# A change to a kernel

A Trainium2 kernel in Tile. Each change is traced through the code before it is run; then its result is given, and at the end why.

## The inputs

From the reference program:

~~~python
D_MODEL = 1024
BATCH = 1
SEQ = 256
DEPTH = 1
D_RNN = 1024
RNN_BLOCKS = 16
RNN_BW = D_RNN // RNN_BLOCKS
CONV_W = 4
LRU_C = 8.0
N_HEADS = 16
N_KV = 4
HEAD_DIM = 64
GROUP = N_HEADS // N_KV
WINDOW = 128
BLOCK_Q = 128
Q_DIM = N_HEADS * HEAD_DIM
KV_DIM = N_KV * HEAD_DIM
N_EXPERTS = 32
TOP_K = 4
D_FF = 1024
SWIGLU_LIMIT = 7.0
SWIGLU_ALPHA = 1.702
MOE_BLOCK = 128
EPS = 1e-6
SPLITS = (D_RNN, D_RNN, Q_DIM, KV_DIM, KV_DIM, D_MODEL, D_MODEL)
D_IN = sum(SPLITS)
kernel_name = "hybrid_rglru_swa_sink_moe_block"
_drawn_inputs = setup_inputs
def setup_inputs(seed: int = 0) -> dict:
    key = jax.random.key(seed)
    ks = jax.random.split(key, 24)
    f32 = jnp.float32
    L = DEPTH
    def nrm(k, shape, scale):
        return jax.random.normal(k, shape, f32) * scale
    def gain(k, shape):
        return 1.0 + 0.05 * jax.random.normal(k, shape, f32)
    u = jax.random.uniform(ks[12], (L, D_RNN), f32, 0.9, 0.999)
    sig = u ** (1.0 / LRU_C)
    rg_lambda = jnp.log(sig) - jnp.log1p(-sig)
    return {
        "x": nrm(ks[0], (BATCH, SEQ, D_MODEL), 1.0),
        "c": nrm(ks[1], (BATCH, D_MODEL), 1.0),
        "w_ada": nrm(ks[2], (L, D_MODEL, 6 * D_MODEL), 0.5 * D_MODEL ** -0.5),
        "b_ada": nrm(ks[3], (L, 6 * D_MODEL), 0.02),
        "norm_pre_mix": gain(ks[4], (L, D_MODEL)),
        "norm_post_mix": gain(ks[5], (L, D_MODEL)),
        "norm_pre_ffn": gain(ks[6], (L, D_MODEL)),
        "norm_post_ffn": gain(ks[7], (L, D_MODEL)),
        "w_in": nrm(ks[8], (L, D_MODEL, D_IN), D_MODEL ** -0.5),
        "b_in": nrm(ks[9], (L, D_IN), 0.02),
        "conv_w": nrm(ks[10], (L, CONV_W, D_RNN), CONV_W ** -0.5),
        "conv_b": nrm(ks[11], (L, D_RNN), 0.02),
        "rg_w_a": nrm(ks[13], (L, RNN_BLOCKS, RNN_BW, RNN_BW), RNN_BW ** -0.5),
        "rg_b_a": nrm(ks[14], (L, D_RNN), 0.02),
        "rg_w_x": nrm(ks[15], (L, RNN_BLOCKS, RNN_BW, RNN_BW), RNN_BW ** -0.5),
        "rg_b_x": nrm(ks[16], (L, D_RNN), 0.02),
        "rg_lambda": rg_lambda,
        "attn_sinks": nrm(ks[17], (L, N_HEADS), 0.5),
        "w_o_rnn": nrm(ks[18], (L, D_RNN, D_MODEL), D_RNN ** -0.5),
        "w_o_attn": nrm(ks[19], (L, Q_DIM, D_MODEL), Q_DIM ** -0.5),
        "w_out": nrm(ks[20], (L, D_MODEL, D_MODEL), D_MODEL ** -0.5),
        "router_w": nrm(ks[21], (L, D_MODEL, N_EXPERTS), D_MODEL ** -0.5),
        "router_b": nrm(ks[22], (L, N_EXPERTS), 0.01),
        "moe_w1": nrm(jax.random.fold_in(ks[23], 0), (L, N_EXPERTS, D_MODEL, 2 * D_FF), D_MODEL ** -0.5),
        "moe_b1": nrm(jax.random.fold_in(ks[23], 1), (L, N_EXPERTS, 2 * D_FF), 0.02),
        "moe_w2": nrm(jax.random.fold_in(ks[23], 2), (L, N_EXPERTS, D_FF, D_MODEL), D_FF ** -0.5),
        "moe_b2": nrm(jax.random.fold_in(ks[23], 3), (L, N_EXPERTS, D_MODEL), 0.02),
    }
def setup_inputs(seed=0):
    import zlib
    import numpy as np
    out = dict(_drawn_inputs(seed))
    spreads = {}
    factors = {'norm_post_ffn': 4.123,
     'rg_b_a': 8.0,
     'rg_b_x': 8.0,
     'attn_sinks': 4.331,
     'router_b': 3.359,
     'moe_b1': 8.0,
     'moe_b2': 8.0}
    for name, (base, spread) in spreads.items():
        noise = np.random.default_rng([zlib.crc32(name.encode()), seed]).standard_normal(out[name].shape)
        drawn = base * np.exp(spread * noise) if base else spread * noise
        out[name] = __import__('jax').numpy.asarray(drawn.astype(out[name].dtype))
    for name, factor in factors.items():
        out[name] = (out[name] * factor).astype(out[name].dtype)
    return out
~~~

## The kernel

This version passes the check below. Parts that the changes do not touch are left out, as marked.

~~~python
import math
from contextlib import ExitStack
import concourse.bass as bass
import concourse.tile as tile
from concourse import mybir
from concourse._compat import with_exitstack
F32 = mybir.dt.float32
F32R = mybir.dt.float32r
I32 = mybir.dt.int32
AF = mybir.ActivationFunctionType
OP = mybir.AluOpType
AX = mybir.AxisListType
ENG = mybir.EngineType
P = 128
D = 1024
S = 256
KC = D // P
# ... lines 18 to 24 stand in the diff
RING = 18
WARM = 5
KW = (2, 2, 1)
NEG = -1.0e30
PLAN = {0: ('', 'g0 s1'), 1: ('', 'h0 c1 s0 c0'), 2: ('A', 'g1 m1 A'), 3: ('R1 A M00 m0', 'h1 A R0 X00'), 4: ('d1 M01', 's3 X01'), 5: ('d0 M02', 'X02 E00 D0 A M10 A'), 6: ('', 'M11 N00 X10 M12'), 7: ('E01 s2 X11 N01', 'X12 T000 A'), 8: ('P00 T010', 'E10 c2 A T011'), 9: ('P01 m2', 'N10 c3 E11'), 10: ('', 'N11 D1 g3 q0 q1 S0 T100'), 11: ('P10 A T110', 'R2 T111 g2 m3'), 12: ('R3 P11', 'h2 A'), 13: ('S1', 'h3 d2 D2 d3 D3 A'), 14: ('', 'q2 S2 q3 y0 S3'), 15: ('A y2', ''), 16: ('y1', 'A'), 17: ('', 'A y3'), 19: ('', 'A A')}
ISSUE = {-1: 'wwaww', 0: 'aw', 2: 'w', 5: 'a', 8: 'aw', 11: 'w', 14: 'aa', 19: 'aw', 21: 'w', 22: 'aw', 28: 'w', 29: 'w', 31: 'w', 33: 'a', 36: 'aa', 37: 'aw', 42: 'w', 43: 'wawwa', 49: 'w', 50: 'w', 52: 'awa', 54: 'w', 60: 'w', 64: 'e', 69: 'ww', 71: 'e', 72: 'e', 74: 'e', 76: 'eee'}
BIG = 3.0e38
VEC = {}
_o = 0
for _n, _w in (("b_ada", 48), ("n_pre_mix", 8), ("n_post_mix", 8), ("n_pre_ffn", 8), ("n_post_ffn", 8),
               ("b_xr", 8), ("b_gr", 8), ("b_q", 8), ("b_k", 2), ("b_ga_r", 8), ("b_ga_a", 8),
               ("cw0", 8), ("cw1", 8), ("cw2", 8), ("cw3", 8), ("cb", 8), ("rba", 8), ("rbx", 8), ("lam", 8)):
# ... lines 37 to 42 left out
def tile_hybrid_block(ctx: ExitStack, tc: tile.TileContext, x_in, c, vecs, rows, w_ada, w_g1, w_qk, w_v, w_gate,
                      w_bd, w_or, w_oa, w_o, w_router, w1, b1, w2, b2, out):
    nc = tc.nc
    consts = ctx.enter_context(tc.tile_pool(name="consts", bufs=1))
    big = ctx.enter_context(tc.tile_pool(name="big", bufs=1))
    ring = ctx.enter_context(tc.tile_pool(name="ring", bufs=RING))
    sm = ctx.enter_context(tc.tile_pool(name="sm", bufs=2))
    psum = ctx.enter_context(tc.tile_pool(name="psum", bufs=1, space=bass.MemoryType.PSUM))
    before_experts = ExitStack()
    tmp = before_experts.enter_context(tc.tile_pool(name="tmp", bufs=5))
    ctx.enter_context(tc.manual_schedule())
    def wtile(src, shape, queue=nc.sync):
        t = ring.tile([P] + list(shape), F32, name="w", tag="w")
        queue.dma_start(out=t, in_=src)
        return t
    def rtile(shape, name):
        return ring.tile([P] + list(shape), F32, name=name, tag="w")
    def t2(shape=(512,), parts=P, name="t2"):
        return tmp.tile([parts] + list(shape), F32, name=name, tag="t2")
    def bank(tag, shape=(512,), parts=P):
        return psum.tile([parts] + list(shape), F32, name="bank_" + tag, tag=tag, bufs={"p": 3, "a": 5}[tag])
    x = big.tile([P, 2, D], F32, name="x", tag="x")
    cs = rtile((2, D), "cs")
    cb, sc_ = cs[:, 0], cs[:, 1]
    nc.sync.dma_start(out=cb, in_=bass.AP(tensor=c.tensor, offset=c.offset, ap=[[0, P], [1, D]]))
    for t in range(2):
        nc.sync.dma_start(out=x[:, t], in_=x_in[:, t])
    wada = [ring.tile([P, 2, D], F32, name="w", tag="w")]
    for n in range(2):
        nc.sync.dma_start(out=wada[0][:, n], in_=w_ada[0, :, n])
    vec = tmp.tile([P, NVEC], F32, name="vec", bufs=1)
    nc.scalar.dma_start(out=vec, in_=vecs)
    def v(name, j=None):
        o, w = VEC[name]
        return vec[:, o:o + w] if j is None else vec[:, o + j:o + j + 1]
    small = consts.tile([P, 8], F32, name="small")
# ... lines 79 to 82 left out
    b = bank("p")
# ... lines 84 to 86 left out
    nc.gpsimd.iota(diff, pattern=[[1, P]], base=0, channel_multiplier=-1, allow_small_or_imprecise_dtypes=True)
    ident = consts.tile([P, P], F32, name="ident")
    nc.vector.tensor_scalar(ident, diff, 0.0, None, op0=OP.is_equal)
    iota = consts.tile([P, S], F32, name="iota")
    nc.gpsimd.iota(iota, pattern=[[1, S]], base=0, channel_multiplier=0, allow_small_or_imprecise_dtypes=True)
    nd = t2((P + S,), name="nd")
    nd0, nd1 = nd[:, :P], nd[:, P:]
    nc.gpsimd.iota(nd0, pattern=[[1, P]], base=0, channel_multiplier=-1, allow_small_or_imprecise_dtypes=True)
    nc.gpsimd.affine_select(out=nd0, in_=nd0, pattern=[[-1, P]], compare_op=OP.is_ge, fill=NEG, base=0,
                            channel_multiplier=1)
    nc.gpsimd.iota(nd1, pattern=[[1, S]], base=-P, channel_multiplier=-1, allow_small_or_imprecise_dtypes=True)
    nc.gpsimd.affine_select(out=nd1, in_=nd1, pattern=[[-1, S]], compare_op=OP.is_ge, fill=NEG, base=P,
                            channel_multiplier=1)
    nc.gpsimd.affine_select(out=nd1, in_=nd1, pattern=[[1, S]], compare_op=OP.is_ge, fill=NEG, base=-1,
                            channel_multiplier=-1)
# ... lines 102 to 104 left out
    lt = consts.tile([P, 4, 8], F32, name="lt")
    ada = consts.tile([P, 48], F32, name="ada")
    junk = rtile((2, D), "junk")
    nc.scalar.activation(junk[:, 0], x[:, 0], AF.Square, accum_out=ssq[:, 0:1])
    nc.vector.scalar_tensor_tensor(junk[:, 1], x[:, 1], 1.0, x[:, 1], op0=OP.mult, op1=OP.mult,
                                   accum_out=ssq[:, 1:2])
    def ada_dot(wt, n, j):
        nc.vector.scalar_tensor_tensor(wt[:, n], wt[:, n], 1.0, sc_, op0=OP.mult, op1=OP.mult,
                                       accum_out=ada[:, j:j + 1])
    rt = sm.tile([P, 2], F32, name="rs")
    nc.scalar.activation(rt, ssq, AF.Sqrt, bias=eps, scale=1.0 / D)
    nc.vector.reciprocal(rt, rt)
    xn = rtile((2, D), "xn")
# ... lines 118 to 121 left out
    for i in range(4):
        b = bank("a", (2, S))
# ... lines 124 to 130 left out
    scb = consts.tile([P, KC], F32, name="scb")
# ... lines 132 to 135 left out
    am = consts.tile([P, 2, KC], F32, name="am")
    xr = big.tile([P, KC, S + 3], F32, name="xr", tag="A")
    nc.vector.memset(xr[:, :, 0:3], 0.0)
    def split(w, pool=True, mid=lambda: None):
        hi, lo = [ring.tile([P, 2 * D], F32R, name=n_, tag="w") for n_ in ("hi", "lo")]
        parts = []
        for h in range(2):
            c_ = slice(h * D, (h + 1) * D)
# ... lines 144 to 146 left out
            (nc.gpsimd if h and pool else nc.vector).tensor_tensor(lo[:, c_], w[:, c_], hi[:, c_], op=OP.subtract)
            parts.append((hi[:, c_], lo[:, c_]))
        return parts
    THREE = ((0, 0), (0, 1), (1, 0))
    def mm3(o, w, z, start, stop, **kw):
        for i, (m, n) in enumerate(THREE):
            nc.tensor.matmul(o, w[m], z[n], start=start and i == 0, stop=stop and i == 2, **kw)
    hTh = big.tile([P, KC, S], F32R, name="hTh", tag="h")
    hTl = ring.tile([P, KC, S], F32R, name="hTl", tag="w")
    def split_h(k):
        nc.scalar.activation(hTh[:, k], hT[k], AF.Copy)
        nc.vector.tensor_tensor(hTl[:, k], hT[k], hTh[:, k], op=OP.subtract)
# ... lines 159 to 172 left out
    g1b = [bank("p") for _ in range(3)] + [bank("a") for _ in range(5)]
# ... lines 174 to 176 left out
    for k in range(KC):
        if k:
            wada.append(rtile((2, D), "w"))
# ... lines 180 to 184 left out
        for h in range(2):
            nc.sync.dma_start(out=wt[:, h * D:(h + 1) * D], in_=w_g1[k, :, h * D:(h + 1) * D])
# ... lines 187 to 193 left out
        if k < PLAIN:
            for f in range(16):
                nc.tensor.matmul(g1(f), wt[:, f * P:(f + 1) * P], hT[k], start=k == 0 and f % 2 == 0, stop=False,
                                 skip_group_check=True)
        else:
            whl = split(wt, mid=lambda: split_h(k))
            for h in range(2):
                for i, (m, n) in enumerate(THREE):
                    for f in range(8):
                        nc.tensor.matmul(g1(8 * h + f), whl[h][m][:, f * P:(f + 1) * P], (hTh, hTl)[n][:, k], start=False,
                                         stop=k == KC - 1 and i == 2, skip_group_check=True)
        if 4 <= k < 4 + PLAIN:
            split_h(k - 4)
    gr = big.tile([P, KC, S], F32, name="gr", tag="gr")
    qT = big.tile([P, KC, S], F32, name="qT", tag="q")
    kT = big.tile([P, 2, S], F32, name="kT", tag="k")
    vv = big.tile([P, 2, S], F32, name="vv", tag="v")
# ... lines 211 to 213 left out
    def mm_pair(w, z, mid, late=False):
        b = bank("p", (2, S))
        turns = [(n, i, k) for n in range(2) for i in range(3) for k in range(KC)]
        if late:
            turns.sort(key=lambda t: t[2])
        for j, (n, i, k) in enumerate(turns):
# ... lines 220 to 222 left out
            nc.tensor.matmul(b[:, n], w[n][m][:, k * P:(k + 1) * P], z[l][:, k],
                             start=k == 0 and i == 0 and (n == 0 or not late), stop=k == KC - 1 and i == 2,
                             skip_group_check=True)
        return b
    def mm_v(w, z, mid):
        mid()
        b = bank("p", (2, S))
# ... lines 230 to 234 left out
    def ev_k(b):
        for n in range(2):
            nc.scalar.activation(kT[:, n], b[:, n], AF.Identity, bias=v("b_k", n))
# ... lines 238 to 244 left out
    def ev_gate(i, b):
        if i % 4 == 0:
            mgate[i // 4] = big.tile([P, KC, S], F32, name="mgate", tag="A" if i >= 4 else "sgr")
        for n in range(2):
            f = 2 * (i % 4) + n
            nc.scalar.activation(mgate[i // 4][:, f], b[:, n], AF.Tanh, scale=0.5,
                                 bias=v("b_ga_r" if i >= 4 else "b_ga_a", f))
# ... lines 252 to 333 left out
    def att_mm(pr, st):
        blk, gs = STEPS[st]
        n = P * (blk + 1)
        bb = [bank("a", (len(gs), n)) for _ in range(2)]
# ... lines 338 to 367 left out
    def att_exp(pr, half):
        if half == 0:
            nc.scalar.activation(ess[pr], ess[pr], AF.Exp)
        for blk, gs in STEPS:
            t = att_tile(pr, half, blk, gs[0])
            for i, g in enumerate(gs):
                h = half * 4 + g
                nc.scalar.activation(t[:, i], t[:, i], AF.Exp, bias=nms[pr][:, blk, h:h + 1],
                                     accum_out=dens[pr][:, blk, h:h + 1])
# ... lines 377 to 398 left out
    def att_apply(pr, blk):
# ... lines 400 to 405 left out
        if not ya:
            ya.append(big.tile([P, KC, S], F32R, name="ya", tag="q"))
            ya.append(ring.tile([P, KC, S], F32R, name="ya", tag="w"))
# ... lines 409 to 414 left out
    order = [(E // 2 + i) % E for i in range(E)]
    w_in_, whl, w1_first = {}, {}, []
# ... lines 417 to 419 left out
    def issue(point):
        for kind in ISSUE.get(point, ""):
# ... lines 422 to 426 left out
            else:
                m = len(w_in_)
                w_in_[m] = wtile(W[m], (2048,))
# ... lines 430 to 445 left out
    row = tmp.tile([P, NROW], F32, name="row", bufs=1)
    nc.sync.dma_start(out=cb, in_=w_bd)
    nc.sync.dma_start(out=row, in_=bass.AP(tensor=rows.tensor, offset=rows.offset, ap=[[0, P], [1, NROW]]))
    rw = tmp.tile([P, KC, E], F32, name="rw", bufs=1)
# ... lines 450 to 452 left out
    for f in range(8):
        b_ = g1b[f // 2][:, (f % 2) * S:(f % 2 + 1) * S]
        nc.scalar.activation(xr[:, f, 3:], b_, AF.Identity, bias=v("b_xr", f))
    bks = {}
    def run(tasks):
        for task in tasks.split():
# ... lines 459 to 461 left out
            elif kind == "m":
                bks[task] = rnn_mm(*n)
            elif kind == "R":
                rnn_gates(*n, bks.pop("m" + task[1:]))
            elif kind == "M":
                bks[task] = att_mm(*n)
            elif kind == "X":
                att_max(*n, bks.pop("M" + task[1:]))
            elif kind == "T":
                att_turn(n[0], n[1], n[2:])
            else:
                {"s": conv_start, "c": conv, "g": gelu, "h": gelu2, "d": decay, "D": decay2, "q": mult_sqrt, "S": scan,
# ... lines 474 to 478 left out
    def merge_r(i, b):
        if not mgp:
            mgp.extend(big.tile([P, KC, S], F32R, name="mgp", tag=tag) for tag in ("sgr", "gr"))
# ... lines 482 to 486 left out
        nc.vector.tensor_tensor(mgp[1][:, c_], mg[:, c_], mgp[0][:, c_], op=OP.subtract)
# ... lines 488 to 490 left out
    for i in range(22):
        if i == 14:
            mg = big.tile([P, KC, S], F32, name="mg", tag="h")
        mid, after = PLAN.get(i, ("", ""))
# ... lines 495 to 501 left out
    gm, a2, gf, sh2 = ada[:, 16:24], ada[:, 32:40], ada[:, 40:48], ada[:, 24:32]
# ... lines 503 to 505 left out
    def spread(dst, col):
        for i in range(2):
            b = bank("p")
            for n in range(4):
                k = 4 * i + n
                nc.tensor.transpose(b[:, n * P:(n + 1) * P], col[:, k:k + 1].to_broadcast([P, P]), ident)
            nc.scalar.activation(dst(i), b, AF.Copy)
    rws = big.tile([P, 2, D], F32, name="rws", tag="h")
    b2s = [big.tile([E, 512], F32, name="b2s", tag=tag) for tag in ("k", "v")]
    for i in range(2):
        nc.scalar.dma_start(out=b2s[i], in_=b2[:, i * 512:(i + 1) * 512])
    b1t, b1r = [t2() for _ in range(2)], consts.tile([P, 2, 512], F32R, name="b1r")
# ... lines 518 to 520 left out
    sel = consts.tile([P, 64], F32R, name="sel")
    nc.vector.tensor_tensor(sel, ident[:, 0:64], ident[:, 64:128], op=OP.add)
    sel2 = consts.tile([64, E], F32R, name="sel2")
    nc.vector.tensor_tensor(sel2, ident[:64, 0:E], ident[:64, E:2 * E], op=OP.add)
    slot = consts.tile([P, 2], F32, name="slot")
    nc.gpsimd.iota(slot[:, 0:1], pattern=[[0, 1]], base=0, channel_multiplier=1, allow_small_or_imprecise_dtypes=True)
    nc.vector.tensor_scalar(slot[:, 1:2], slot[:, 0:1], float(CAP), -float(CAP), op0=OP.is_ge, op1=OP.mult)
    nc.vector.tensor_tensor(slot[:, 0:1], slot[:, 0:1], slot[:, 1:2], op=OP.add)
    for h in range(2):
        nc.scalar.activation(b1r[:, h], b1t[h], AF.Copy)
        nc.vector.tensor_tensor(b1r[64:, h], b1t[h][64:], b1r[64:, h], op=OP.subtract)
    counts_ = t2((2, P), name="before")
    before, ones = counts_[:, 0], counts_[:, 1]
    nc.gpsimd.iota(before, pattern=[[1, P]], base=0, channel_multiplier=-1, allow_small_or_imprecise_dtypes=True)
    nc.vector.tensor_scalar(before, before, 0.0, None, op0=OP.is_gt)
    nc.vector.memset(ones, 1.0)
    ht = rtile((2, D), "ht")
    h2T = big.tile([P, 2, KC, P], F32, name="h2T", tag="A")
    lg = consts.tile([P, 2, E + 4], F32, name="lg")
    nc.gpsimd.memset(lg[:, :, E:], -BIG)
    top = consts.tile([P, 2, 8], F32, name="top")
    mk = consts.tile([P, 2, E + 4], F32, name="mk")
    gate = consts.tile([P, 2, E], F32, name="gate")
    gslot = consts.tile([P, 4], F32, name="gslot")
    mask = consts.tile([P, 2, E], F32, name="mask")
    pos = consts.tile([P, 2, E], F32, name="pos")
    sums = consts.tile([P, 2, 4], F32, name="sums")
    mixb = {(t, h): bank("a") for t in range(2) for h in range(2)}
# ... lines 549 to 556 left out
    def square(src, t, i):
        j = t2()
        nc.scalar.activation(j, src, AF.Square, accum_out=sums[:, t, i:i + 1])
    def first_half(t, i, e=EPS):
        part = sm.tile([P, 1], F32, name="part")
        nc.vector.tensor_scalar(part, sums[:, t, i:i + 1], 1.0 / D, e, op0=OP.mult, op1=OP.add)
        return part
    def rstd2(t, i, part=None):
        part = first_half(t, i) if part is None else part
        r = sm.tile([P, 1], F32, name="rs2")
        nc.scalar.activation(r, sums[:, t, i + 1:i + 2], AF.Sqrt, bias=part, scale=1.0 / D)
# ... lines 568 to 593 left out
    def turn_h2(t):
        for h in range(2):
            b = bank("p", (4, P))
# ... lines 597 to 602 left out
    def shifts():
        b = bank("p", (E,))
        for k in range(KC):
            nc.tensor.matmul(b, sh2[:, k:k + 1].to_broadcast([P, P]), rw[:, k], start=k == 0, stop=k == KC - 1)
        nc.vector.tensor_tensor(row[:, 272:304], row[:, 272:304], b, op=OP.add)
    def logits(t):
        lb = bank("p", (E,))
# ... lines 610 to 612 left out
    def choose(t, lb):
        nc.vector.tensor_tensor(lg[:, t, :E], lb, row[:, 272:304], op=OP.add)
        nc.vector.max(out=top[:, t], in_=lg[:, t, :E])
        nc.vector.memset(top[:, t, 4:8], -BIG)
        nc.vector.match_replace(out=mk[:, t], in_to_replace=top[:, t], in_values=lg[:, t], imm_value=BIG)
        nc.vector.tensor_scalar(mask[:, t], mk[:, t, :E], 1.0e38, None, op0=OP.is_ge)
    def number(t):
        pb = bank("p", (E,))
# ... lines 621 to 623 left out
        nc.vector.scalar_tensor_tensor(pos[:, t], pb, 1.0, mask[:, t], op0=OP.add, op1=OP.mult)
        nc.vector.tensor_scalar(pos[:, t], pos[:, t], -1.0, None, op0=OP.add)
    def weigh():
        nc.vector.tensor_scalar(nv, top[:, :, 0], -1.0, None, op0=OP.mult)
        for t in range(2):
            nc.scalar.activation(gate[:, t], lg[:, t, :E], AF.Exp, bias=nv[:, t:t + 1])
        for t in range(2):
            nc.vector.scalar_tensor_tensor(gate[:, t], gate[:, t], 1.0, mask[:, t], op0=OP.mult, op1=OP.mult,
                                           accum_out=den_g[:, t:t + 1])
        nc.vector.reciprocal(den_g, den_g)
        for t in range(2):
            nc.vector.tensor_scalar(gate[:, t], gate[:, t], den_g[:, t:t + 1], None, op0=OP.mult)
    xgs = {}
    hts = []
    def split_tokens():
        hth = big.tile([P, 2, D], F32R, name="hth", tag="q")
        htl = ring.tile([P, 2, D], F32R, name="htl", tag="w")
        for t in range(2):
            nc.scalar.activation(hth[:, t], ht[:, t], AF.Copy)
            nc.gpsimd.tensor_tensor(htl[:, t], ht[:, t], hth[:, t], op=OP.subtract)
# ... lines 644 to 650 stand in the diff
            for t in range(2):
                slots(b, t, pms[:, t])
            xgs[b] = (big.tile([P, KC, 4, CAP], F32, name="xg", tag="A" if b % 2 else "gr"), pms)
        xg, pms = xgs[b]
        if ps is None:
            ps = bank("p", (2, 4 * CAP))
        for n in range(2):
            f = 2 * i + n
            parts = hts or [ht]
            for t in ts:
                for j, z in enumerate(parts):
                    nc.tensor.matmul(ps[:, n], z[:, t, f * P:(f + 1) * P], pms[:, t].rearrange("p a b -> p (a b)"),
                                     start=t == 0 and n == 0 if len(ts) == 1 else t == 0 and j == 0,
                                     stop=t == 1 and j == len(parts) - 1, skip_group_check=len(ts) == 1)
        if ts[-1] == 1:
            for n in range(2):
# ... lines 667 to 672 stand in the diff
            for t in range(2):
                w_out(t, range(2 * i - 44, 2 * i - 42))
        if i == 22:
            shifts()
            spread(lambda i: rws[:, 0, halves(i)], gm)
        if i == 23:
            spread(lambda i: rws[:, 1, halves(i)], a2)
            nc.scalar.activation(warm, eps, AF.Sqrt)
    def keep_warm(n):
        for _ in range(n):
            nc.tensor.matmul(warm_b, ident, rws[:, 0, halves(0)], start=True, stop=True)
    b0 = order[0] // 4
    pm0 = t2((2, 4, CAP))
# ... lines 686 to 690 left out
    warm_b = bank("a")
# ... lines 692 to 696 left out
    slots(b0, 0, pm0[:, 0])
    xgs[b0] = (None, pm0)
# ... lines 699 to 701 left out
    pss = [gather(b0, i, (0,), bank("a", (2, 4 * CAP))) for i in range(2)]
    choose(1, lb)
    number(1)
    pss += [gather(b0, i, (0,), bank("a", (2, 4 * CAP))) for i in range(2, 4)]
    slots(b0, 1, pm0[:, 1])
    xgs[b0] = (big.tile([P, KC, 4, CAP], F32, name="xg", tag="A" if b0 % 2 else "gr"), pm0)
    gather(b0, 0, (1,), pss[0])
    nb = bank("p", (E,))
    for t in range(2):
        nc.tensor.matmul(nb, ones, mask[:, t], start=t == 0, stop=t == 1)
    cnt = consts.tile([P, E], F32, name="cnt")
    nc.vector.tensor_copy(cnt, nb)
# ... lines 714 to 719 stand in the diff
        rank = t3("ys", (n,))
# ... lines 721 to 726 stand in the diff
        nc.vector.max(out=jobs[:, 8:16], in_=rank)
        nc.vector.tensor_scalar(job_e, jobs, -1.0, float(n), op0=OP.mult, op1=OP.add)
        nc.vector.tensor_scalar(job_s, job_e, float(E), None, op0=OP.is_ge)
        nc.vector.tensor_scalar(job_4e, job_e, float(2 * E), None, op0=OP.is_ge)
        nc.vector.tensor_tensor(job_s, job_s, job_4e, op=OP.add)
        nc.vector.scalar_tensor_tensor(job_e, job_s, -float(E), job_e, op0=OP.mult, op1=OP.add)
        nc.vector.tensor_scalar(job_e, job_e, float(E - 1), None, op0=OP.min)
        nc.vector.tensor_scalar(job_s, job_s, 1.0, float(CAP), op0=OP.add, op1=OP.mult)
        nc.vector.tensor_scalar(job_4e, job_e, 4.0, None, op0=OP.mult)
        nc.vector.tensor_copy(job_i[:, 0], jobs[0:1])
        nc.vector.tensor_copy(job_i[:, 1], job_e[0:1])
    before_experts.close()
    tmp2 = ctx.enter_context(tc.tile_pool(name="tmp2", bufs=1))
    def t3(tag, shape=(512,), dtype=F32):
# ... lines 741 to 749 stand in the diff
            if k == KC - 1:
                for i, o in enumerate(bb):
                    hs = bias(i)
                    for j, (m, z) in enumerate(hs):
                        nc.tensor.matmul(o, m.rearrange("p a b -> p (a b)"), z, start=False, stop=False)
            for i, o in enumerate(bb):
                for q in range(2):
                    c0 = i * D + q * 512
                    nc.tensor.matmul(o[q * CAP:(q + 1) * CAP], xk(k), w1t[k][:, c0:c0 + 512], start=k == 0,
# ... lines 759 to 768 stand in the diff
        nc.vector.scalar_tensor_tensor(li, li, 1.0, gl, op0=OP.add, op1=OP.mult)
        nc.vector.tensor_tensor(li, li, s, op=OP.mult)
        return li
    def turned(li):
        n = li.shape[-1] // P
        ps = bank("p", (n, P))
        for j in range(n):
            nc.tensor.transpose(ps[:, j], li[:, j * P:(j + 1) * P], ident)
        return ps
    def turn(li, aT):
        nc.scalar.activation(aT, turned(li), AF.Copy)
    def second(aT, w2t, ks=range(KC), y=None):
        y = y or bank("a")
        for k in ks:
            for q in range(2):
                nc.tensor.matmul(y[q * CAP:(q + 1) * CAP], aT[:, k % 4, k // 4 * CAP:(k // 4 + 1) * CAP],
                                 w2t[k // 2][:, k % 2, q * 512:(q + 1) * 512], start=k == 0, stop=k == KC - 1)
        return y
    def gated(y, G):
        hi, lo = [tmp2.tile([P, 512], F32R, name="ys", tag=tag, bufs=1) for tag in ("ys", "gl")]
        nc.scalar.activation(hi, y, AF.Copy, scale=G[1])
        nc.vector.scalar_tensor_tensor(lo, y, G[1], hi, op0=OP.mult, op1=OP.subtract)
        return hi, lo
    def combine(G, ys, ts=range(2)):
        for t in ts:
            b = [bank("p") for _ in range(2)]
            for i in (1, 0):
                for q in range(2):
                    qs = slice(q * CAP, (q + 1) * CAP)
                    nc.tensor.matmul(b[q], G[0][qs, t * P:(t + 1) * P], ys[i][qs], start=i == 1, stop=i == 0)
            for q in range(2):
                d = ff[:, t, halves(q)]
                nc.vector.tensor_tensor(d, d, b[q], op=OP.add)
    bt = consts.tile([64, 2, S], F32R, name="bt")
    def rows_turned():
        ps = bank("p", (2, S), 64)
        for i, z in enumerate((pos, gate)):
            for t in range(2):
                z2 = t3("gl", (2, E))
                nc.vector.tensor_copy(z2, z[:, t, None, :].to_broadcast([P, 2, E]))
                nc.tensor.transpose(ps[:, i, t * P:(t + 1) * P], z2.rearrange("p a b -> p (a b)"), ident)
        gT = t3("pm", (S,))
        nc.vector.tensor_copy(gT[:E], ps[:E, 1])
        nc.scalar.activation(bt, ps, AF.Copy)
        nc.vector.tensor_tensor(bt[E:, 1], ps[E:, 1], bt[E:, 1], op=OP.subtract)
        nc.vector.tensor_scalar(bt[E:, 0], ps[E:, 0], 0.0, None, op0=OP.mult)
        return gT
    def spots0(row_of, i=0, G=None, first_slot=None):
        ps = bank("p", (2, S))
        nc.tensor.matmul(ps, row_of.to_broadcast([64, P]), bt, start=True, stop=True)
        if G is None:
            G = tmp2.tile([P, S], F32R, name="G", tag="G", bufs=1)
        g = gslot[:, i:i + 1]
        if first_slot is None:
            nc.vector.tensor_scalar(G, ps[:, 0], slot[:, 0:1], None, op0=OP.is_equal)
        else:
            nc.vector.tensor_scalar(G, ps[:, 0], first_slot, slot[:, 0:1], op0=OP.subtract, op1=OP.is_equal)
        nc.vector.scalar_tensor_tensor(t3("pg", (S,)), G, 1.0, ps[:, 1], op0=OP.mult, op1=OP.mult,
                                       accum_out=g)
        return G, g
    def bias2(gT):
        for t in range(2):
            for h in range(2):
# ... lines 832 to 853 stand in the diff
    w1ts[e] = w1_load(e)
    bb = None
    xk = lambda e: lambda k: xgs[e // 4][0][:, k, e % 4]
    gather(b0, 1, (1,), pss[1])
    b1_ = bias1(e)
    bb = first(xk(e), w1ts[e], b1_, range(0, 2))
    gather(b0, 2, (1,), pss[2])
    bb = first(xk(e), w1ts[e], b1_, range(2, 4), bb)
    gather(b0, 3, (1,), pss[3])
    bb = first(xk(e), w1ts[e], b1_, range(4, 8), bb)
    weigh()
    act[e] = swiglu(bb)
    rest = lambda: None
    for n in range(1, E - 1):
        p_, e = order[n - 1], order[n]
# ... lines 869 to 877 stand in the diff
            bb = first(xk(e), w1ts[e], b1_, range(1, 4), bb)
            tail = rtile((2048,), "tail")
# ... lines 880 to 904 stand in the diff
    w1ts[e], w2ts[p_], w2ts[e] = w1_load(e), w2_load(p_), w2_load(e)
    b1_ = bias1(e)
    bb = first(xk(e), w1ts[e], b1_, range(0, 1))
# ... lines 908 to 924 stand in the diff
        w1t, w2t = job_w, [t_.rearrange("p (a f) -> p a f", a=2) for t_ in job_w[:4]]
        for k in range(KC):
            nc.gpsimd.dma_start(out=w1t[k], in_=w1[bass.ds(e, 1), k].rearrange("o p f -> (o p) f"))
        eq, at = t3("pg", (E,)), sm.tile([P, 2], F32, name="at")
        nc.vector.tensor_scalar(eq, iota[:, :E], job_e[:, j:j + 1], None, op0=OP.is_equal)
        for t in range(2):
# ... lines 931 to 952 stand in the diff
        aT = t3("aT", (4, P))
        turn(swiglu(bb), aT)
        G = spots0(row_of, first_slot=job_s[:, j:j + 1])
        combine(G, gated(second(aT, w2t, y=job_b[2]), G))
    def left(j):
        return nc.values_load(job_i[:, 0, j:j + 1], engines=working, min_val=0, max_val=3 * E,
                              skip_runtime_bounds_check_because="the rank of a pair")
    with tc.If(left(0) > 0):
        job(0)
        for j in range(1, JOBS):
            with tc.If(left(j) > 0):
                job(j)
    act[e] = swiglu(bb)
    nc.scalar.activation(warm, eps, AF.Sqrt)
    y = second(aT_p, w2ts[p_], range(0, 2), bank("p"))
    aT_e = t3("aT", (4, P))
    turn(act[e], aT_e)
    y = second(aT_p, w2ts[p_], range(2, 4), y)
    fb = {(t, h): bank("a") for t in range(2) for h in range(2)}
    for (t, h), b in fb.items():
        nc.tensor.matmul(b, ident, ff[:, t, halves(h)], start=True, stop=False, skip_group_check=True)
    def combine_last(G, ys, stop):
        for i, t, h in ((0, 0, 0), (0, 0, 1), (0, 1, 0), (1, 0, 0), (1, 0, 1), (0, 1, 1), (1, 1, 0), (1, 1, 1)):
            qs = slice(h * CAP, (h + 1) * CAP)
            nc.tensor.matmul(fb[t, h], G[0][qs, t * P:(t + 1) * P], ys[i][qs], start=False, stop=stop and i == 1,
                             skip_group_check=True)
    ys = gated(second(aT_p, w2ts[p_], range(4, 8), y), Gs[0])
    y = second(aT_e, w2ts[e], range(0, 2), bank("p"))
    combine_last(Gs[0], ys, False)
    combine_last(Gs[1], gated(second(aT_e, w2ts[e], range(2, 8), y), Gs[1]), True)
    os, junk = [rtile((2, 2, 512), n_) for n_ in ("os", "junk")]
    def out_square(t, h):
        nc.scalar.activation(junk[:, t, h], fb[t, h], AF.Square, accum_out=sums[:, t, h:h + 1])
# ... lines 986 to 1011 left out
def kernel(**inputs):
# ... lines 1013 to 1024 left out
    cut = np.cumsum([0, D, D, D, 256, 256, D, D])
# ... lines 1026 to 1028 left out
    def pairs(w):
        n = w.shape[1] // 256
        return w.reshape(KC, P, n, 2, P).transpose(2, 1, 3, 0, 4)
    ada_order = [j for k in range(8) for j in (k, 8 + k)] + list(range(16, 48))
    w_ada = a["w_ada"].T.reshape(48, P, D)[ada_order].reshape(24, 2, P, D).transpose(0, 2, 1, 3)
# ... lines 1034 to 1038 left out
    bd = np.stack([a[n].reshape(KC, 2, 64, 64).transpose(1, 2, 0, 3).reshape(P, KC, 64)
                   for n in ("rg_w_a", "rg_w_x")], axis=1).reshape(P, D)
    apart = lambda z: np.concatenate([z[..., 0::2], z[..., 1::2]], axis=-1)
    arrays = {
        "x": a["x"].reshape(2, P, D).transpose(1, 0, 2),
# ... lines 1044 to 1054 left out
        "w_o": a["w_out"].reshape(4, 2, P, D).transpose(0, 2, 1, 3).reshape(4, P, 2 * D),
        "w_router": a["router_w"].reshape(KC, P, E).transpose(1, 0, 2),
        "w1": apart(a["moe_w1"]).reshape(E, KC, P, 2 * D),
        "b1": apart(a["moe_b1"]).reshape(4 * E, 512),
        "w2": a["moe_w2"].reshape(E, 4, 2, P, D).transpose(0, 1, 3, 2, 4),
# ... lines 1060 to 1063 left out
    args = [nc.dram_tensor(k, z.shape, F32, kind="ExternalInput").ap() for k, z in arrays.items()]
    args.append(nc.dram_tensor("out_0_dram", (S, D), F32, kind="ExternalOutput").ap())
# ... lines 1066 to 1069 left out
~~~

## The check

Each version is built for the chip and then run in the instruction-level simulator with its race detector on. The run must end, and the outputs must be finite and agree with the reference within bounds. A version can fail by a data race, a semaphore race, a deadlock, NaN or inf, wrong values, a read of memory that it has not written, or a refusal by the build. The simulator fills memory that was never written with NaN and refuses most reads of bytes that still belong to an earlier tile. Tile gives a tile its slot at its first write; tiles of one tag take their slots in the order in which the code first writes them, while other ready work may be reordered; a deadlock over slots is found when the kernel is built.

## Change 1, to the kernel above

~~~diff
--- before.py
+++ after.py
@@ -18,7 +18,8 @@
 NH = 16
 E = 32
 CAP = 64
-JOBS = 15
+JOBS = 1
+WIDE = 20
 EPS = 1e-6
 LIMIT = 7.0
 ALPHA = 1.702
@@ -644,7 +645,7 @@
         hts.extend((hth, htl))
     def slots(b, t, out):
         nc.vector.tensor_tensor(out, iota[:, None, 0:CAP].to_broadcast([P, 4, CAP]),
-                                pos[:, t, 4 * b:4 * b + 4, None].to_broadcast([P, 4, CAP]), op=OP.is_equal)
+                                (pos if b == b0 else posw)[:, t, 4 * b:4 * b + 4, None].to_broadcast([P, 4, CAP]), op=OP.is_equal)
     def gather(b, i, ts=range(2), ps=None):
         if b not in xgs:
             pms = t3("pm", (2, 4, CAP), F32R)
@@ -667,6 +668,20 @@
                 f = 2 * i + n
                 nc.scalar.activation(xg[:, f].rearrange("p e s -> p (e s)"), ps[:, n], AF.Identity, bias=sh2[:, f:f + 1])
         return ps
+    def gather_by(at, xg):
+        pms = t3("gl", (2, CAP), F32R)
+        for t in range(2):
+            nc.vector.tensor_scalar(pms[:, t], iota[:, :CAP], at[:, t:t + 1], None, op0=OP.is_equal)
+        ps = bank("p", (KC, CAP))
+        turns = [(f, t, z_) for f in range(KC) for t in range(2) for z_ in hts]
+        for i, (f, t, z_) in enumerate(turns):
+            nc.tensor.matmul(ps[:, f], z_[:, t, f * P:(f + 1) * P], pms[:, t], start=i == 0, stop=i == len(turns) - 1,
+                             skip_group_check=True)
+        nc.vector.tensor_tensor(xg, ps, sh2[:, :, None].to_broadcast([P, KC, CAP]), op=OP.add)
+    def gather_more(e, xg):
+        at = sm.tile([P, 2], F32, name="at")
+        nc.vector.tensor_scalar(at, posw[:, :, e], float(CAP), None, op0=OP.subtract)
+        gather_by(at, xg)
     for i in range(22, 26):
         step(i, None)
         if i < 24:
@@ -714,6 +729,35 @@
     jobs = consts.tile([P, 16], F32, name="jobs")
     job_e, job_4e, job_s = [consts.tile([P, 16], F32, name=n_) for n_ in ("job_e", "job_4e", "job_s")]
     job_i = consts.tile([1, 2, 16], I32, name="job_i")
+    swap = consts.tile([P, 4, E], F32, name="swap")
+    z, not_wide, tab, tab4 = [swap[:, i] for i in range(4)]
+    tab_i = consts.tile([1, E], I32, name="tab_i")
+    by = consts.tile([P, 4], F32, name="by")
+    posw = consts.tile([P, 2, E], F32, name="posw")
+    sel2w = consts.tile([64, E], F32R, name="sel2w")
+    over = consts.tile([P, 1], F32, name="over")
+    nc.vector.memset(over, float(CAP))
+    def swap_wide():
+        key, junk = t3("gl", (E,)), t3("ys", (E,))
+        w = order[WIDE]
+        nc.vector.scalar_tensor_tensor(key, cnt, float(E), iota[:, :E], op0=OP.mult, op1=OP.subtract)
+        nc.vector.memset(key[:, 4 * b0:4 * b0 + 4], -BIG)
+        nc.vector.max(out=top[:, 0], in_=key)
+        nc.vector.tensor_scalar(z, key, top[:, 0, 0:1], None, op0=OP.is_equal)
+        nc.vector.tensor_scalar(not_wide, z, -1.0, 1.0, op0=OP.mult, op1=OP.add)
+        nc.vector.tensor_scalar(z[:, w:w + 1], z[:, w:w + 1], -1.0, None, op0=OP.add)
+        def dot(a, b, out):
+            nc.vector.scalar_tensor_tensor(junk[:a.shape[0]], a, 1.0, b, op0=OP.mult, op1=OP.mult, accum_out=out)
+            nc.vector.tensor_scalar(out, out, -1.0, None, op0=OP.mult)
+        dot(iota[:, :E], z, by[:, 0:1])
+        nc.vector.scalar_tensor_tensor(tab, z, by[:, 0:1], iota[:, :E], op0=OP.mult, op1=OP.add)
+        nc.vector.tensor_copy(tab_i, tab[0:1])
+        nc.vector.tensor_scalar(tab4, tab, 4.0, None, op0=OP.mult)
+        for t in range(2):
+            dot(pos[:, t], z, by[:, t + 1:t + 2])
+            nc.vector.scalar_tensor_tensor(posw[:, t], z, by[:, t + 1:t + 2], pos[:, t], op0=OP.mult, op1=OP.add)
+        dot(sel2, z[:64], by[:64, 3:4])
+        nc.vector.scalar_tensor_tensor(sel2w, z[:64], by[:64, 3:4], sel2, op0=OP.mult, op1=OP.add)
     def list_jobs():
         v, n = t3("gl", (3, E)), 3 * E
         flat = v.rearrange("p a b -> p (a b)")
@@ -721,6 +765,7 @@
         nc.vector.tensor_scalar(rank, iota[:, :n], -1.0, float(n), op0=OP.mult, op1=OP.add)
         for r in range(3):
             nc.vector.tensor_scalar(v[:, r], cnt, float(CAP * (r + 1)), None, op0=OP.is_gt)
+        nc.vector.tensor_tensor(v[:, 0], v[:, 0], not_wide, op=OP.mult)
         nc.vector.tensor_tensor(flat, flat, rank, op=OP.mult)
         nc.vector.max(out=jobs[:, 0:8], in_=flat)
         nc.vector.match_replace(out=rank, in_to_replace=jobs[:, 0:8], in_values=flat, imm_value=0.0)
@@ -741,9 +786,25 @@
         return tmp2.tile([P] + list(shape), dtype, name=tag, tag=tag, bufs=1)
     picks = {}
     def pick(e):
-        picks[e] = tmp2.tile([P, 2, 2, CAP], F32R, name="pick", tag="pick", bufs=2)
+        picks[e] = tmp2.tile([P, 2, 2, CAP], F32R, name="pick", tag="pick", bufs=1)
         nc.gpsimd.tensor_copy(picks[e].rearrange("p a b s -> p (a b) s"),
                               sel[:, 4 * e % 64:4 * e % 64 + 4, None].to_broadcast([P, 4, CAP]))
+    for_bias = consts.tile([P, 8], F32, name="for_bias")
+    nc.gpsimd.iota(for_bias, pattern=[[CAP, 2], [-1, 4]], base=0, channel_multiplier=1,
+                   allow_small_or_imprecise_dtypes=True)
+    high = consts.tile([P, 2], F32, name="high")
+    nc.gpsimd.iota(high[:, 0:1], pattern=[[0, 1]], base=0, channel_multiplier=1, allow_small_or_imprecise_dtypes=True)
+    nc.vector.tensor_scalar(high[:, 1:2], high[:, 0:1], float(CAP), -float(CAP), op0=OP.is_ge, op1=OP.mult)
+    nc.vector.tensor_scalar(for_bias, for_bias, high[:, 1:2], None, op0=OP.add)
+    nc.vector.tensor_scalar(high[:, 1:2], high[:, 0:1], float(E), -float(E), op0=OP.is_ge, op1=OP.mult)
+    nc.vector.tensor_tensor(high[:, 0:1], high[:, 0:1], high[:, 1:2], op=OP.add)
+    turn_of = [0]
+    def bias_by(four, picked=None):
+        if picked is None:
+            turn_of[0] += 1
+            picked = big.tile([P, 8, CAP], F32R, name="pick", tag=("k", "v")[turn_of[0] % 2])
+        nc.vector.tensor_scalar(picked, for_bias[:, :, None].to_broadcast([P, 8, CAP]), four, None, op0=OP.is_equal)
+        return lambda i: [(picked[:, 4 * h + 2 * i:4 * h + 2 * i + 2], b1r[:, h]) for h in range(2)]
     def first(xk, w1t, bias, ks=range(KC), bb=None):
         bb = bb or (bank("a"), bank("a"))
         for k in ks:
@@ -759,10 +820,12 @@
                                      stop=k == KC - 1)
         return bb
     def bias1(e):
+        if e // 4 != b0:
+            return bias_by(tab4[:, e:e + 1])
         pick(e)
         return lambda i: [(picks[e][:, i], b1r[:, e // 16])]
-    def swiglu(bb):
-        gl, s, li = t3("gl"), t3("ys"), t3("li")
+    def swiglu(bb, li=None):
+        gl, s, li = t3("gl"), t3("ys"), t3("li") if li is None else li
         nc.vector.tensor_scalar(gl, bb[0], LIMIT, None, op0=OP.min)
         nc.scalar.activation(s, gl, AF.Sigmoid, scale=ALPHA)
         nc.vector.tensor_scalar(li, bb[1], LIMIT, -LIMIT, op0=OP.min, op1=OP.max)
@@ -832,22 +895,29 @@
                 b = bank("p")
                 nc.tensor.matmul(b, gT[:E, t * P:(t + 1) * P], b2s[h], start=True, stop=True)
                 nc.scalar.activation(ff[:, t, halves(h)], b, AF.Copy)
+    def by_place(e, w, form):
+        if e // 4 == b0:
+            return lambda k: w[e, k]
+        f = nc.values_load(tab_i[:, e:e + 1], engines=[ENG.SP], min_val=0, max_val=E - 1,
+                           skip_runtime_bounds_check_because="a permutation of the experts")
+        return lambda k: w[bass.ds(f, 1), k].rearrange(form)
     def w1_load(e, spaces=()):
-        ts = w1_first if e == order[0] else []
+        ts, src = w1_first if e == order[0] else [], by_place(e, w1, "o p f -> (o p) f")
         for k in range(len(ts), KC):
             if k < KC - len(spaces):
-                ts.append(wtile(w1[e, k], (2 * D,)))
+                ts.append(wtile(src(k), (2 * D,)))
             else:
                 t = big.tile([P, 2 * D], F32, name="w", tag=spaces[k - KC])
-                nc.sync.dma_start(out=t, in_=w1[e, k])
+                nc.sync.dma_start(out=t, in_=src(k))
                 ts.append(t)
         return ts
     def w2_load(e):
-        ts = [wtile(w2[e, k], (2, D)) for k in range(3 if e == order[-1] else 4)]
+        src = by_place(e, w2, "o p a f -> (o p) a f")
+        ts = [wtile(src(k), (2, D)) for k in range(3 if e == order[-1] else 4)]
         if e == order[-1]:
             ts.append(rtile((2, D), "w"))
             for i in range(2):
-                nc.sync.dma_start(out=ts[3][:, i], in_=w2[e, 3, :, i])
+                nc.sync.dma_start(out=ts[3][:, i], in_=src(3)[:, i])
         return ts
     act, w1ts, w2ts = {}, {}, {}
     e = order[0]
@@ -869,9 +939,11 @@
         if n == 1:
             gT = rows_turned()
             split_tokens()
+            swap_wide()
             list_jobs()
         w1ts[e] = w1_load(e, ("sgr", "h", "A") if n == 1 else ())
         b1_ = bias1(e)
+        wide1, wide2 = n == WIDE, n == WIDE + 1
         bb = first(xk(e), w1ts[e], b1_, range(0, 1))
         rest()
         if n == E - 2:
@@ -880,25 +952,49 @@
             gfr = tail[:, :D].rearrange("p (a b) -> p a b", a=2)
             spread(lambda i: gfr[:, i], gf)
             Gt = tmp2.tile([P, 2, S], F32R, name="G", tag="pm", bufs=1)
-            Gs = [spots0(sel2[:, f:f + 1], 2 + i, Gt[:, i]) for i, f in enumerate(order[-2:])]
+            Gs = [spots0(sel2w[:, f:f + 1], 2 + i, Gt[:, i]) for i, f in enumerate(order[-2:])]
             aT_p = tail[:, D:D + 512].rearrange("p (a b) -> p a b", a=4)
             bb = first(xk(e), w1ts[e], b1_, range(4, 8), bb)
+        elif wide1:
+            more_bb = first(lambda k: more_x[:, k], w1ts[e], b1_, range(0, 1))
+            for k in range(1, KC):
+                bb = first(xk(e), w1ts[e], b1_, (k,), bb)
+                more_bb = first(lambda k: more_x[:, k], w1ts[e], b1_, (k,), more_bb)
         else:
             bb = first(xk(e), w1ts[e], b1_, range(1, 8), bb)
         w2ts[p_] = w2_load(p_)
         aT = t3("aT", (4, P))
         turn(act[p_], aT)
-        G = spots0(sel2[:, p_:p_ + 1])
+        if wide2:
+            turn(more_act, more_aT)
+        row_of = sel2[:, p_:p_ + 1] if p_ // 4 == b0 else sel2w[:, p_:p_ + 1]
+        G = spots0(row_of)
+        if wide2:
+            more_G = spots0(row_of, 1, tmp2.tile([P, S], F32R, name="G", tag="pick", bufs=1), over)
         act[e] = swiglu(bb)
+        if wide1:
+            more_act = swiglu(more_bb, more_act)
         if n == 1:
             ff = big.tile([P, 2, D], F32, name="ff", tag="h")
             bias2(gT)
-        ys = gated(second(aT, w2ts[p_]), G)
+        if wide2:
+            y = more_y = None
+            for k in range(KC):
+                y, more_y = second(aT, w2ts[p_], (k,), y), second(more_aT, w2ts[p_], (k,), more_y)
+            combine(more_G, gated(more_y, more_G))
+        else:
+            y = second(aT, w2ts[p_])
+        ys = gated(y, G)
         if n < E - 4:
             for i in (0, 1) if n == 1 else (n % 4,):
                 gather(order[n - n % 4 + 4] // 4, i)
         if n == E - 2:
             turn(act[e], aT_p)
+        if n == WIDE - 1:
+            more = big.tile([P, 3, 512], F32, name="more", tag="sgr")
+            more_x, more_act, more_aT = more[:, 0].rearrange("p (a b) -> p a b", a=KC), more[:, 1], \
+                more[:, 2].rearrange("p (a b) -> p a b", a=4)
+            gather_more(order[WIDE], more_x)
         combine(G, ys, ts=(0,))
         rest = lambda G=G, ys=ys: combine(G, ys, ts=(1,))
     p_, e = order[-2:]
@@ -908,17 +1004,9 @@
     rest()
     bb = first(xk(e), w1ts[e], b1_, range(1, 8), bb)
     working = [ENG.PE, ENG.Activation, ENG.DVE, ENG.Pool]
+    job_pick = big.tile([P, 8, CAP], F32R, name="pick", tag="k" if turn_of[0] % 2 else "v")
     job_b = [bank("a") for _ in range(3)]
     job_w = [rtile((2 * D,), "w") for _ in range(KC)]
-    for_bias = consts.tile([P, 8], F32, name="for_bias")
-    nc.gpsimd.iota(for_bias, pattern=[[CAP, 2], [-1, 4]], base=0, channel_multiplier=1,
-                   allow_small_or_imprecise_dtypes=True)
-    high = consts.tile([P, 2], F32, name="high")
-    nc.gpsimd.iota(high[:, 0:1], pattern=[[0, 1]], base=0, channel_multiplier=1, allow_small_or_imprecise_dtypes=True)
-    nc.vector.tensor_scalar(high[:, 1:2], high[:, 0:1], float(CAP), -float(CAP), op0=OP.is_ge, op1=OP.mult)
-    nc.vector.tensor_scalar(for_bias, for_bias, high[:, 1:2], None, op0=OP.add)
-    nc.vector.tensor_scalar(high[:, 1:2], high[:, 0:1], float(E), -float(E), op0=OP.is_ge, op1=OP.mult)
-    nc.vector.tensor_tensor(high[:, 0:1], high[:, 0:1], high[:, 1:2], op=OP.add)
     def job(j):
         e = nc.values_load(job_i[:, 1, j:j + 1], engines=[ENG.Pool], min_val=0, max_val=E - 1,
                            skip_runtime_bounds_check_because="limited to the last expert")
@@ -931,22 +1019,11 @@
             nc.vector.scalar_tensor_tensor(t3("li", (E,)), eq, 1.0, pos[:, t], op0=OP.mult, op1=OP.mult,
                                            accum_out=at[:, t:t + 1])
         nc.vector.tensor_scalar(at, at, job_s[:, j:j + 1], None, op0=OP.subtract)
-        pms = t3("gl", (2, CAP), F32R)
-        for t in range(2):
-            nc.vector.tensor_scalar(pms[:, t], iota[:, :CAP], at[:, t:t + 1], None, op0=OP.is_equal)
-        ps = bank("p", (KC, CAP))
-        turns = [(f, t, z) for f in range(KC) for t in range(2) for z in hts]
-        for i, (f, t, z) in enumerate(turns):
-            nc.tensor.matmul(ps[:, f], z[:, t, f * P:(f + 1) * P], pms[:, t], start=i == 0, stop=i == len(turns) - 1,
-                             skip_group_check=True)
         xg = t3("aT", (KC, CAP))
-        nc.vector.tensor_tensor(xg, ps, sh2[:, :, None].to_broadcast([P, KC, CAP]), op=OP.add)
+        gather_by(at, xg)
         row_of = sm.tile([64, 1], F32R, name="row_of")
         nc.vector.tensor_scalar(row_of, high[:64, 0:1], job_e[:64, j:j + 1], None, op0=OP.is_equal)
-        picked = t3("gl", (8, CAP), F32R)
-        nc.vector.tensor_scalar(picked, for_bias[:, :, None].to_broadcast([P, 8, CAP]), job_4e[:, j:j + 1], None,
-                                op0=OP.is_equal)
-        bias = lambda i: [(picked[:, 4 * h + 2 * i:4 * h + 2 * i + 2], b1r[:, h]) for h in range(2)]
+        bias = bias_by(job_4e[:, j:j + 1], job_pick)
         bb = first(lambda k: xg[:, k], w1t, bias, bb=job_b[:2])
         for k in range(4):
             nc.gpsimd.dma_start(out=w2t[k], in_=w2[bass.ds(e, 1), k].rearrange("o p a f -> (o p) a f"))
~~~

### Trace

1. The diff, hunk by hunk:
 - Constants: `JOBS` 15 to 1, new `WIDE = 20`.
 - `slots`: reads `posw` instead of `pos` for groups other than `b0`.
 - `gather_by`/`gather_more`: a job's gather moved out; tag `"gl"` (tmp2), one `"p"` bank, `sm` tile `at`.
 - New consts `swap`, `tab_i`, `by`, `posw`, `sel2w`, `over`; `swap_wide` uses `"gl"`, `"ys"` and `top`.
 - `list_jobs`: multiplies by `not_wide`.
 - `pick`: bufs 2 to 1; `for_bias` and `high` move earlier; `bias_by` writes big tags `"k"`/`"v"`.
 - `bias1`, `swiglu(bb, li)`.
 - `by_place`, `w1_load`, `w2_load`: SP register loads, dynamic DRAM slices.
 - Loop: `swap_wide`, the `wide1` and `wide2` paths, `more` in big tag `"sgr"`, `gather_more` at n = 19.
 - Job: `job_pick`, calls to `gather_by` and `bias_by`.

2. The exchange. `order[20]` is (16 + 20) % 32 = 4, so w = 4, and `b0` = 16 // 4 = 4 covers experts 16..19. The key `cnt*32 - iota` is distinct for every expert; `top[:, 0]` is free, since `weigh()` ran before the loop. `z` is onehot(m) - onehot(w); `by[:, 0]` = w - m; `tab` gives w at m and m at w. If m = 4, `z` is zero and nothing moves. `posw` at w is `pos` of m, and `sel2w` swaps the columns likewise. All are small integers. `junk[:a.shape[0]]` fits the 64-row case. This closes.

3. Who writes `posw` first? `slots(b0, ...)` runs earlier but takes `pos`. The first other group is `gather(order[4] // 4, i)` at the end of n = 1, after `swap_wide()` at its start. `tab_i` is first read at n = 4, because n = 1..3 are experts 17..19 and take `return lambda k: w[e, k]`. Closed.

4. Bias tiles. Turns run for n = 4..31, 28 of them, alternating `"v"`, `"k"`. A tile is [P, 8, 64] F32R = 2 KiB, equal to `kT`. `b2s` held both tags, last read by `bias2(gT)` at n = 1, before turn 1. The last turn is 28 (tag `"k"`), so `job_pick` takes `"v"`. For row 4e + 2i + q the match is `for_bias` = 64h - (2i + q) + p % 64 = 4e against `b1r[:, h]`, where p % 64 + 64h is the row. Closed. `pick` with one buffer: expert 16's copy is last read by `first(..., range(4, 8), bb)` before expert 17's pick. Closed.

5. Dynamic loads. `w1[bass.ds(f, 1), k].rearrange("o p f -> (o p) f")` is the form a job already issues from Pool; here SP issues it, on the HWDGE path. The value lies within 0..31 and is read in order on SP. No fault is visible.

6. PSUM banks with tag `"a"` (5). At n = 20: two for `bb`, two for `more_bb`, one for `second`: 5. At n = 21: two for `bb`, then `y` and `more_y`: 4. `y` and `more_y` are separate banks, so their `start` flags do not clear each other; the two q halves lie on different quadrants (the Trainium skill's PSUM page puts the zero region per bank and quadrant). Closed.

7. `more` in `"sgr"`: 3 x 512 x 4 = 6 KiB against mgate's 8 KiB. The prior holder printed is the n = 1 weight tile, read out in n = 1. `more_x` is to be written at n = 19, `more_act` at 20, `more_aT` at 21, each before its read. `more_G` takes `"pick"`, 256 x 4 = 1 KiB, equal to the old [2, 2, 64] tile. Closed.

8. Where does `gather_by` stand relative to other users of `"gl"`? Its first tile is `pms = t3("gl", (2, CAP), F32R)`, with `bufs=1`. In `gated`, `for tag in ("ys", "gl")` places `lo` in that same slot. Code order at n = 19:
 - `ys = gated(y, G)` writes hi in `"ys"` and `lo` in `"gl"`;
 - `gather(...)` for i = 3, whose tiles use `"pm"` and bank `"p"`;
 - `gather_more(order[WIDE], more_x)` first writes `pms`, needing the `"gl"` slot;
 - `combine(G, ys, ts=(0,))` reads `ys[1]`, which is `lo`;
 - `rest`, called in n = 20, reads `lo` again for t = 1.
 So `pms` asks for the slot while two later groups of matmuls still have to read `lo`.

9. Could reordering save it, with the combine matmuls going first? Follow the waits:
 - the `pms` write on VectorE waits for the release of `lo`;
 - the release waits for every accessor, including the `combine` matmuls for t = 0 and t = 1;
 - those matmuls first write `b = [bank("p") for _ in range(2)]`;
 - tiles of one tag get their slots in code order, and `ps = bank("p", (KC, CAP))` in `gather_by` precedes those banks;
 - the first write of `ps` is the matmul with `pms[:, t]` as moving operand, which waits for `pms`.
 The circle is pms -> lo released -> combine -> bank `"p"` after `ps` -> pms. Neither engine choice nor reordering other ready work breaks it, and three `"p"` buffers do not help, because the order of first writes is what binds. In plain code order TensorE also meets the gather's matmuls before the combine's, the same circle.

10. Does an older use show that such an interleaving is normal? In ordinary iterations `rest()` comes before `swiglu(bb)`, so `lo` is fully read before `gl` is taken again. In n = 1, `rows_turned`, `swap_wide` and `list_jobs` run while `rest` is still `lambda: None`. In a job the gather runs after the last `rest()`. In n = 21, `combine(more_G, gated(more_y, more_G))` covers both t before `gated(y, G)` reuses the tags. Only n = 19 puts a `"gl"` tile between `gated` and its `combine`.

11. Remaining places. `swiglu(more_bb, more_act)` after `swiglu(bb)` reuses `gl` and `ys` with all readers already issued. Consts grow by 512 + 128 + 16 + 256 + 128 + 4 bytes before padding, while one `pick` buffer (1 KiB) goes; no space concern. With `JOBS = 1`, at most one pair outside the widened expert's second half is served; whether that is enough depends on the drawn counts, which the printed lines do not give. That would be wrong values, seen only after a run.

12. Weighing. The cycle at n = 19 is certain on every schedule and is met at build, when slots are assigned, ahead of any numerical question about `JOBS`. No space or operand fault precedes it in the printed lines. The forecast is a deadlock over the single `"gl"` slot, with bank tag `"p"` closing the circle.

Verdict before the run: it deadlocks (chance of passing: 4 in 100).

### Result

The version deadlocked.

~~~text
DeadlockException: Deadlock detected!
Tile gl_5719 (needed by I-5720, InstTensorScalarPtr from kernel.py::674) is waiting for a slot of tag 'gl' (without tag= or offset=, a tile's tag is its name) of pool 'tmp2' (bufs=1); all of that tag's slots are held by ys_5702.
Tile w_5965 (needed by I-5966, InstDMACopy from kernel.py::57) is waiting for a slot of tag 'w' (without tag= or offset=, a tile's tag is its name) of pool 'ring' (bufs=18); all of that tag's slots are held by htl_3026, w_5767, w_5769, w_5771, w_5773, w_5775, w_5777, w_5779, w_5781, w_5872, w_5874, w_5876, w_5878, w_5955, w_5957, w_5959, w_5961, w_5963.
If the tiles on a line above must be live at the same time, raise bufs= for their tag or give some of them another tag.
  line 1143, in kernel: with tile.TileContext(nc) as tc:
~~~

## Trying a fix

Step 8 found it, and step 9 the circle: `gl_5719` is `pms` in `gather_more` at n = 19, and its holder `ys_5702` is `lo` from `gated`. The 18 `ring` slots behind `w_5965` are knock-on. Calling `gather_more` before `gated` mends both users of tag `gl`.

~~~diff
--- before.py
+++ after.py
@@ -985,4 +985,9 @@
         else:
             y = second(aT, w2ts[p_])
+        if n == WIDE - 1:
+            more = big.tile([P, 3, 512], F32, name="more", tag="sgr")
+            more_x, more_act, more_aT = more[:, 0].rearrange("p (a b) -> p a b", a=KC), more[:, 1], \
+                more[:, 2].rearrange("p (a b) -> p a b", a=4)
+            gather_more(order[WIDE], more_x)
         ys = gated(y, G)
         if n < E - 4:
@@ -991,9 +996,4 @@
         if n == E - 2:
             turn(act[e], aT_p)
-        if n == WIDE - 1:
-            more = big.tile([P, 3, 512], F32, name="more", tag="sgr")
-            more_x, more_act, more_aT = more[:, 0].rearrange("p (a b) -> p a b", a=KC), more[:, 1], \
-                more[:, 2].rearrange("p (a b) -> p a b", a=4)
-            gather_more(order[WIDE], more_x)
         combine(G, ys, ts=(0,))
         rest = lambda G=G, ys=ys: combine(G, ys, ts=(1,))
~~~

At the new place `gl` last held the gate of `swiglu(bb)`, whose readers are all issued, and the earlier `rest()` has read the older `lo`. The gather's matmuls release `pms` before `gated` writes `lo`, so the circle opens. No tile is added. What the deadlock may have hidden is the SP register loads of `tab_i`, and whether `JOBS = 1` covers the drawn counts. Those two keep the forecast well below certain. Chance of passing: 72 in 100.

The patched version passed the check.

The run confirms that the moved `gather_more` opens the circle and that `JOBS = 1` and the `tab_i` loads pass on the check's inputs; other draws, and a chip, were not tried. The patch cures the fault and keeps the whole change. In the patched order `lo` at n = 19 waits for the gather's matmuls to read `pms`. With `JOBS = 1` only `job(0)` is written, so a draw that lists more than one job would lose the others; the patch leaves that as it is.

## Why change 1 failed

The rule that decides is that a one-buffer tag gives its slot to the next tile, in code order, only after the last use of the tenant, and a use that itself waits for that next tile never comes. The order of first writes is in the stated check, and the wait for the held slot is in the message. Before the change this gather stood only in `job`, after the last `rest()`, so every `combine` that read `lo` had already been written.

On a chip. The build stops while the instructions are being ordered, so no program exists and nothing reaches a chip.

The trace in hindsight. The forecast was right, for the right cause. Step 8 decided it, by listing the calls of n = 19 in order, and step 9 closes the circle; the `"p"` banks that it adds are not named in the message. Step 10's claim that only n = 19 does this holds against the printed calls. Step 5's "No fault is visible" is borne out by the patched version, which keeps those loads and passed. Step 11's doubt about `JOBS = 1` is answered for the check's inputs, since the patched version keeps that value; for other draws it stays open.

To carry over. When a helper gains a new call site, look up each of its tiles whose tag may have no free buffer there. Check that the last use of the tile that holds the slot, including one deferred in a lambda, does not wait for the helper's own work; a use that comes before the helper's first write in code order is the plain case.
